# Weight hi/lo split and its handshakes reworked to half-unit granularity across the DMA, scalar, gpsimd and tensor queues

A Trainium2 kernel in raw Bass, reviewed for correctness before it was run.

## The reference

~~~python
import jax, jax.numpy as jnp
from jax import lax
import numpy as np
D_MODEL = 1024
BATCH = 1
SEQ = 512
DEPTH = 2
DIL_GROUPS = ((128, 1), (512, 4), (2048, 16))
N_GROUPS = 3
A_HEADS = 8
A_HEAD_DIM = 64
A_WIDTH = N_GROUPS * A_HEADS * A_HEAD_DIM
A_OUT = A_HEADS * A_HEAD_DIM
ROT_DIM = A_HEAD_DIM // 4
ROPE_THETA = 500000.0
ATT_BLOCK = 128
NEG_INF = -1e30
R_HEADS = 4
R_KEY_DIM = 128
R_VAL_DIM = 256
R_QK = R_HEADS * R_KEY_DIM
R_V = R_HEADS * R_VAL_DIM
R_CHUNK = 128
R_ROT_BASE = 10000.0
D_FF = 4 * D_MODEL
NORM_EPS = 1e-6
_SIZES = (A_WIDTH, A_WIDTH, A_WIDTH, R_QK, R_QK, R_V, R_V, D_MODEL, D_MODEL)
D_IN = sum(_SIZES)
SPLIT_POINTS = tuple(sum(_SIZES[:i + 1]) for i in range(len(_SIZES) - 1))
kernel_name = "dilated_attn_retention_gated_hybrid"
def rmsnorm(x, g):
    xf = x.astype(jnp.float32)
    y = xf * lax.rsqrt(jnp.mean(xf * xf, axis=-1, keepdims=True) + NORM_EPS)
    return (y * g.astype(jnp.float32)).astype(x.dtype)
def rotary(x, pos, rot_dim, base):
    half = rot_dim // 2
    inv = 1.0 / (base ** (jnp.arange(half, dtype=jnp.float32) / half))
    ang = pos.astype(jnp.float32)[:, None] * inv[None, :]
    cos = jnp.cos(ang)[None, :, None, :]
    sin = jnp.sin(ang)[None, :, None, :]
    xr = x[..., :rot_dim].astype(jnp.float32)
    x1, x2 = xr[..., :half], xr[..., half:]
    rot = jnp.concatenate([x1 * cos - x2 * sin, x1 * sin + x2 * cos], axis=-1).astype(x.dtype)
    return jnp.concatenate([rot, x[..., rot_dim:]], axis=-1)
def dilated_group_attention(q, k, v, window, dilation):
    b, s, h, dh = q.shape
    span = dilation * ATT_BLOCK
    L = -(-s // span) * span
    n_sub = L // dilation
    nb = n_sub // ATT_BLOCK
    reach = window // dilation
    def to_blocks(t):
        t = jnp.pad(t, ((0, 0), (0, L - s), (0, 0), (0, 0)))
        t = t.reshape(b, n_sub, dilation, h, dh).transpose(0, 2, 3, 1, 4)
        return t.reshape(b, dilation, h, nb, ATT_BLOCK, dh)
    def with_prev(t):
        prev = jnp.pad(t, ((0, 0), (0, 0), (0, 0), (1, 0), (0, 0), (0, 0)))[:, :, :, :-1]
        return jnp.concatenate([prev, t], axis=-2)
    qb, kb, vb = to_blocks(q), to_blocks(k), to_blocks(v)
    kk, vv = with_prev(kb), with_prev(vb)
    scores = jnp.einsum('brhnqd,brhnkd->brhnqk', qb, kk).astype(jnp.float32) * (dh ** -0.5)
    qi = jnp.arange(ATT_BLOCK)[:, None]
    kj = jnp.arange(2 * ATT_BLOCK)[None, :]
    dist = qi + ATT_BLOCK - kj
    band = (dist >= 0) & (dist <= reach)
    blk = jnp.arange(nb)[:, None, None]
    mask = band[None] & ((blk > 0) | (kj >= ATT_BLOCK)[None])
    scores = jnp.where(mask, scores, NEG_INF)
    m = jnp.max(scores, axis=-1, keepdims=True)
    p = jnp.exp(scores - m)
    den = jnp.sum(p, axis=-1, keepdims=True)
    out = jnp.einsum('brhnqk,brhnkd->brhnqd', (p / den).astype(v.dtype), vv)
    lse = (m + jnp.log(den))[..., 0]
    def from_blocks(t):
        rest = t.shape[5:]
        t = t.reshape((b, dilation, h, n_sub) + rest)
        t = jnp.moveaxis(t, 3, 1)
        return t.reshape((b, L, h) + rest)[:, :s]
    return from_blocks(out), from_blocks(lse)
def retention(q, k, v):
    b, s, h, dk = q.shape
    dv = v.shape[-1]
    nc = s // R_CHUNK
    C = R_CHUNK
    lg = jnp.log1p(-(2.0 ** (-5.0 - jnp.arange(h, dtype=jnp.float32))))
    def chunks(t, d):
        return t.astype(jnp.float32).reshape(b, nc, C, h, d).transpose(0, 3, 1, 2, 4)
    qc = chunks(q, dk)
    kc = chunks(k, dk) * (dk ** -0.5)
    vc = chunks(v, dv)
    idx = jnp.arange(C, dtype=jnp.float32)
    diff = idx[:, None] - idx[None, :]
    decay = jnp.where(diff >= 0, jnp.exp(diff[None] * lg[:, None, None]), 0.0)
    zeta = jnp.exp((C - 1 - idx)[None, :] * lg[:, None])
    xi = jnp.exp((idx + 1)[None, :] * lg[:, None])
    chunk_decay = jnp.exp(C * lg)[None, :, None, None]
    inner_s = jnp.einsum('bhncd,bhnmd->bhncm', qc, kc) * decay[None, :, None]
    inner = jnp.einsum('bhncm,bhnme->bhnce', inner_s, vc)
    kv = jnp.einsum('bhncd,bhnce->bhnde', kc * zeta[None, :, None, :, None], vc)
    def step(state, kv_i):
        return state * chunk_decay + kv_i, state
    _, prev_states = lax.scan(step, jnp.zeros((b, h, dk, dv), jnp.float32), jnp.moveaxis(kv, 2, 0))
    prev_states = jnp.moveaxis(prev_states, 0, 2)
    cross = jnp.einsum('bhncd,bhnde->bhnce', qc * xi[None, :, None, :, None], prev_states)
    out = inner + cross
    return out.transpose(0, 2, 3, 1, 4).reshape(b, s, h, dv)
def hybrid_layer(x, g_mix, w_in, w_a, w_b, w_o, g_ffn, w_up, w_down):
    b, s, _ = x.shape
    pos = jnp.arange(s)
    hn = rmsnorm(x, g_mix)
    proj = hn @ w_in
    qa, ka, va, qr, kr, vr, gr, ga, gb = jnp.split(proj, SPLIT_POINTS, axis=-1)
    def heads_a(t):
        return t.reshape(b, s, N_GROUPS * A_HEADS, A_HEAD_DIM)
    qa = rotary(heads_a(qa), pos, ROT_DIM, ROPE_THETA).reshape(b, s, N_GROUPS, A_HEADS, A_HEAD_DIM)
    ka = rotary(heads_a(ka), pos, ROT_DIM, ROPE_THETA).reshape(b, s, N_GROUPS, A_HEADS, A_HEAD_DIM)
    va = va.reshape(b, s, N_GROUPS, A_HEADS, A_HEAD_DIM)
    outs, lses = [], []
    for gi, (window, dilation) in enumerate(DIL_GROUPS):
        o, l = dilated_group_attention(qa[:, :, gi], ka[:, :, gi], va[:, :, gi], window, dilation)
        outs.append(o.astype(jnp.float32))
        lses.append(l)
    wts = jax.nn.softmax(jnp.stack(lses, axis=0), axis=0)
    y_a = jnp.sum(wts[..., None] * jnp.stack(outs, axis=0), axis=0).astype(x.dtype)
    y_a = y_a.reshape(b, s, A_OUT) @ w_a
    qr = rotary(qr.reshape(b, s, R_HEADS, R_KEY_DIM), pos, R_KEY_DIM, R_ROT_BASE)
    kr = rotary(kr.reshape(b, s, R_HEADS, R_KEY_DIM), pos, R_KEY_DIM, R_ROT_BASE)
    ret = retention(qr, kr, vr.reshape(b, s, R_HEADS, R_VAL_DIM))
    ret = ret * lax.rsqrt(jnp.mean(ret * ret, axis=-1, keepdims=True) + NORM_EPS)
    y_b = (jax.nn.silu(gr.astype(jnp.float32)) * ret.reshape(b, s, R_V)).astype(x.dtype) @ w_b
    merged = jax.nn.sigmoid(ga) * y_a + jax.nn.sigmoid(gb) * y_b
    x = x + merged @ w_o
    h2 = rmsnorm(x, g_ffn)
    x = x + jnp.square(jax.nn.relu(h2 @ w_up)) @ w_down
    return x
def setup_inputs(seed: int = 0) -> dict:
    key = jax.random.key(seed)
    ks = jax.random.split(key, 10)
    f32 = jnp.float32
    def w(k, shape, fan_in):
        return jax.random.normal(k, shape, f32) * (fan_in ** -0.5)
    def gain(k, shape):
        return 1.0 + 0.05 * jax.random.normal(k, shape, f32)
    return {
        "x": jax.random.normal(ks[0], (BATCH, SEQ, D_MODEL), f32),
        "mix_norm": gain(ks[1], (DEPTH, D_MODEL)),
        "w_in": w(ks[2], (DEPTH, D_MODEL, D_IN), D_MODEL),
        "w_a": w(ks[3], (DEPTH, A_OUT, D_MODEL), A_OUT),
        "w_b": w(ks[4], (DEPTH, R_V, D_MODEL), R_V),
        "w_o": w(ks[5], (DEPTH, D_MODEL, D_MODEL), D_MODEL),
        "ffn_norm": gain(ks[6], (DEPTH, D_MODEL)),
        "w_up": w(ks[7], (DEPTH, D_MODEL, D_FF), D_MODEL),
        "w_down": w(ks[8], (DEPTH, D_FF, D_MODEL), D_FF),
        "final_norm": gain(ks[9], (D_MODEL,)),
    }
def reference(x, mix_norm, w_in, w_a, w_b, w_o, ffn_norm, w_up, w_down, final_norm):
    for layer in range(DEPTH):
        x = hybrid_layer(x, mix_norm[layer], w_in[layer], w_a[layer], w_b[layer], w_o[layer],
                         ffn_norm[layer], w_up[layer], w_down[layer])
    return rmsnorm(x, final_norm)
_drawn_inputs = setup_inputs
def setup_inputs(seed=0):
    import zlib
    import numpy as np
    out = dict(_drawn_inputs(seed))
    spreads = {}
    factors = {}
    for name, (base, spread) in spreads.items():
        noise = np.random.default_rng([zlib.crc32(name.encode()), seed]).standard_normal(out[name].shape)
        drawn = base * np.exp(spread * noise) if base else spread * noise
        out[name] = __import__('jax').numpy.asarray(drawn.astype(out[name].dtype))
    for name, factor in factors.items():
        out[name] = (out[name] * factor).astype(out[name].dtype)
    return out
~~~

## The kernel before

This version passed the check below.

Parts that the change does not touch are left out, as marked.

~~~python
from contextlib import ExitStack
import concourse.bass as bass
from concourse import mybir
P = 128
F32 = mybir.dt.float32
F32R = mybir.dt.float32r
BF16 = mybir.dt.bfloat16
ALU = mybir.AluOpType
ACT = mybir.ActivationFunctionType
EPS = 1e-6
SHUFFLE = [(i + 8 if i < 8 else i - 8) if i < 16 else i for i in range(32)]
UNIT_CREDIT = 2
MM_CREDIT = 4
BANK_CREDIT = 1
def trunk(nc, a):
    S = a["x"].shape[1]
    D = a["x"].shape[2]
    DEPTH = a["w_in"].shape[0]
    KT = D // P
    TB = S // P
    FF = a["w_up"].shape[2]
    GROUPS, PAIRS = 3, 4
    DH = 64
    A_W = GROUPS * PAIRS * P
    RH, RV = 4, 256
    AW = PAIRS * P
    KA = AW // P
    CH = FF // D
    COL_QR = 3 * A_W
    COL_VR = COL_QR + 2 * RH * P
    COL_GR = COL_VR + RH * RV
    COL_GA = COL_GR + RH * RV
    COL_GB = COL_GA + D
    V_U, P_U, G_U, O_U, M_U = 2, 6, 4, 2, 8
    V0 = 0
    P0 = V0 + GROUPS * V_U
    G0 = P0 + PAIRS * P_U
    O0 = G0 + 4 * G_U
    M0 = O0 + 2 * O_U
    LU = M0 + CH * M_U
    LQ = LU - P0
    with ExitStack() as ctx:
        def sb(name, shape, dt):
            return ctx.enter_context(nc.sbuf_tensor(name, shape, dt))
        def ps(name, cols):
            return ctx.enter_context(nc.psum_tensor(name, [P, cols], F32))
        def sem(name):
            return ctx.enter_context(nc.semaphore(name))
        x = sb("x", [P, KT, S], F32)
        h_hi = sb("h_hi", [P, KT, S], F32R)
        h_lo = sb("h_lo", [P, KT, S], F32R)
        raw = [sb(f"w_raw{i}", [P, 2048], F32) for i in range(2)]
        w_hi = [sb(f"w_hi{i}", [P, 2048], F32R) for i in range(2)]
        w_lo = [sb(f"w_lo{i}", [P, 2048], F32R) for i in range(2)]
        tables = sb("tables", [P, 4, S], F32)
        cosA, sinA, cosR, sinR = (tables[:, i, :] for i in range(4))
# ... lines 57 to 62 left out
        ones_r = sb("ones_r", [P, P], F32)
        gains = sb("gains", [P, 2 * DEPTH + 1, KT], F32)
        gain = sb("gain", [P, 2, KT], F32)
        std = sb("std", [P, 2 * TB], F32)
# ... lines 67 to 71 left out
        def at(scope, name, shape, dt):
            off = top.get(scope, zone0)
            n = 2 if dt == BF16 else 4
            for d in shape[1:]:
                n *= d
# ... lines 77 to 84 left out
        ST = at("P", "ST", [P, sum(range(1, TB + 1)) * P], F32)
# ... lines 86 to 134 left out
        landed = [sem(f"landed{i}") for i in range(2)]
        hi_done = sem("hi_done")
        lo_done = sem("lo_done")
        mm_done = sem("mm_done")
        bank_free = [sem(f"bank_free{i}") for i in range(2)]
# ... lines 140 to 196 left out
            return v.rearrange("p (m r) -> p r m", r=4)
        block = ctx.enter_context(nc.Block())
        w_in_t = a["w_in"].rearrange("l (k p) (t c) -> l p k t c", p=P, c=P)
        w_in_u = a["w_in"].rearrange("l (k p) (t c) -> l p k t c", p=P, c=2 * P)
        w_in_v = a["w_in"].rearrange("l (k p) (t c) -> l p k t c", p=P, c=4 * P)
        w_a_u = a["w_a"].rearrange("l (k p) (t c) -> l p k t c", p=P, c=2 * P)
        w_b_u = a["w_b"].rearrange("l (k p) (t c) -> l p k t c", p=P, c=2 * P)
        w_o_u = a["w_o"].rearrange("l (k p) (t c) -> l p k t c", p=P, c=2 * P)
        w_up_u = a["w_up"].rearrange("l (k p) (t c) -> l p k t c", p=P, c=2 * P)
        w_down_u = a["w_down"].rearrange("l (f k p) (t c) -> l p f k t c", p=P, k=KT, c=2 * P)
        @block.sync
        def _(sp):
            sp.dma_start(ident[:], a["ident"]).then_inc(ident_in, 16)
            for i in range(2):
                c = slice(i * D // 2, (i + 1) * D // 2)
                sp.dma_start(x_nat[:, :, c], a["x"].rearrange("b (t p) d -> p (b t) d", p=P)[:, :, c]).then_inc(x_in[i], 16)
            sp.dma_start(gains[:], a["gains"]).then_inc(const_in, 16)
            def load(n, s, halves):
                sp.wait_ge(lo_done, n - 2 + 1 + UNIT_CREDIT)
                for dst, src in halves:
                    sp.dma_start(dst, src).then_inc(landed[s], 16)
            def tiles(s, v, t0, t1):
                d = raw[s][:].rearrange("p (k o c) -> p k o c", o=2, c=P)
                return [(d[:, :, 0, :], v[:, :, t0, :]), (d[:, :, 1, :], v[:, :, t1, :])]
            def cols(s, v, t, kt=KT):
                d = raw[s][:].rearrange("p (k c) -> p k c", k=KT)
                m = kt // 2
                return [(d[:, 0:m, :], v[:, 0:m, t, :]), (d[:, m:kt, :], v[:, m:kt, t, :])]
            with sp.Fori(0, DEPTH) as l:
                with sp.Fori(0, GROUPS) as g:
                    for u in range(V_U):
                        d = raw[u][:].rearrange("p (k c) -> p k c", k=4)
                        load(l * LU + V0 + g * V_U + u, u,
                             [(d[:, m:m + 2, :], w_in_v[l, :, 4 * u + m:4 * u + m + 2, 2 * GROUPS + g, :])
                              for m in (0, 2)])
                sp.wait_ge(rot_out, l * 8 * PAIRS + 1)
                sp.dma_start(tables[:], a["tables"]).then_inc(tables_in, 16)
                with sp.Fori(0, PAIRS) as i:
                    n = l * LU + P0 + i * P_U
                    for g in range(GROUPS):
                        load(n + g, g % 2, tiles(g % 2, w_in_t[l], PAIRS * g + i, PAIRS * (GROUPS + g) + i))
                    load(n + 3, 1, tiles(1, w_in_t[l], COL_QR // P + i, COL_QR // P + RH + i))
                    load(n + 4, 0, cols(0, w_in_u[l], COL_VR // 256 + i))
                    sp.wait_ge(st_out, (l * PAIRS + i) * TB + 1)
                    sp.dma_start(decay[:], a["decay"][i]).then_inc(decay_in, 16)
                    load(n + 5, 1, cols(1, w_in_u[l], COL_GR // 256 + i))
                with sp.Fori(0, 4) as p:
                    n = l * LU + G0 + p * G_U
                    load(n + 0, 0, cols(0, w_in_u[l], COL_GA // 256 + p))
                    load(n + 1, 1, cols(1, w_in_u[l], COL_GB // 256 + p))
                    load(n + 2, 0, cols(0, w_b_u[l], p))
                    load(n + 3, 1, cols(1, w_a_u[l], p, KA))
                with sp.Fori(0, 2) as i:
                    for u in range(O_U):
                        load(l * LU + O0 + i * O_U + u, u, cols(u, w_o_u[l], 2 * i + u))
                with sp.Fori(0, CH) as c:
                    n = l * LU + M0 + c * M_U
                    for u in range(4):
                        load(n + u, u % 2, cols(u % 2, w_up_u[l], 4 * c + u))
                    for u in range(4):
                        load(n + 4 + u, u % 2, cols(u % 2, w_down_u[l, :, c], u))
            sp.wait_ge(lo_done, DEPTH * LU - 1 + UNIT_CREDIT)
            sp.sem_inc(landed[0], 32)
            out_v = a["out"].rearrange("b (t p) d -> (b t) p d", p=P)
            for b in range(TB):
                sp.wait_ge(f_staged, b + 1)
                sp.dma_start(out_v[b], stage[:, b % 2, :]).then_inc(out_done[b % 2], 16)
            for s in out_done:
                sp.wait_ge(s, 16 * TB // 2)
        @block.scalar
        def _(act):
            act.wait_ge(const_set, 4)
            def split_unit(half, n, s):
                act.wait_ge(landed[s], half * 32 + 32)
                act.wait_ge(mm_done, n * 2 - 2 + MM_CREDIT)
                nc.scalar.copy(w_hi[s][:], raw[s][:]).then_inc(hi_done, 1)
            def ahead(l, base, per, i, u):
                k = u + 1
                split_unit(l * (LU // 2) + base // 2 + i * (per // 2) + k // 2, l * LU + base + i * per + k, k % 2)
            def banks(l, base, per, i, u):
                return l * LQ + base - P0 + i * per + u
            def square_and_split(J, k):
                if k >= 2:
                    act.wait_ge(sum_done, J * (KT - 1) + max(k - 2, 1))
                nc.scalar.activation(sq[:, k % 2, :], x[:, k, :], ACT.Square).then_inc(sq_done, 1)
                act.wait_ge(hn_done, J * KT + k + 1)
                nc.scalar.copy(h_hi[:, k, :], hn[:, k % 2, :]).then_inc(h_hi_done, 1)
            def rms(J):
                act.wait_ge(mean_done, J + 1)
                nc.scalar.activation(std[:], rb[:, 0:2 * TB], ACT.Sqrt, bias=eps[:]).then_inc(std_done, 1)
            for k in range(KT):
                act.wait_ge(x_turned, k + 1)
                nc.scalar.copy(x[:, k, :], pj[k % 2][:]).then_inc(x_init, 1)
                if k == 1:
                    act.wait_ge(landed[0], 32)
                    nc.scalar.copy(w_hi[0][:], raw[0][:]).then_inc(hi_done, 1)
                act.wait_ge(x_init, k + 1)
                square_and_split(0, k)
            with act.Fori(0, DEPTH) as l:
                ahead(l, V0, V_U, 0, 0)
                rms(2 * l)
                with act.Fori(0, GROUPS - 1) as g:
                    ahead(l, V0, V_U, g, 1)
                    ahead(l, V0, V_U, g, 2)
                ahead(l, V0, V_U, GROUPS - 1, 1)
                with act.Fori(0, PAIRS) as i:
                    J = l * PAIRS + i
                    n = l * LU + P0 + i * P_U
                    q = banks(l, P0, P_U, i, 0)
                    def tile(u, o):
                        act.wait_ge(mm_done, (n + u) * 2 + o + 1 + MM_CREDIT)
                    def rot_in(u, o):
                        t = 2 * u + o
                        tile(u, o)
                        act.wait_ge(rot_out, J * 8 + t + 1)
                        if u < GROUPS:
                            nc.scalar.copy(rot[0][:], pj[o][:]).then_inc(bank_free[o], 1)
                        else:
                            nc.scalar.copy(rot[0][:], pj[o][:])
                            nc.scalar.copy(swp[0:64, :], pj[o][64:128, :])
                            nc.scalar.copy(swp[64:128, :], pj[o][0:64, :]).then_inc(bank_free[o], 1)
                    def exp(b):
                        act.wait_ge(att_masked, J * 8 + b + 1)
# ... lines 320 to 322 left out
                    def probT_out(b):
                        act.wait_ge(att_turned, J * 8 + b + 1)
                        if b >= 1:
                            act.wait_ge(att_pv, J * 8 + b)
                        nc.scalar.copy(probT[:], pt[:, 0:S + 2 * P]).then_inc(att_probT, 1)
                    for u in range(GROUPS):
                        ahead(l, P0, P_U, i, u)
# ... lines 330 to 344 left out
                    def vR_out(o):
                        tile(4, o)
                        if o == 0:
                            act.wait_ge(ret_mm, J * 2 + 1 + 1)
                        for half in range(2):
                            b = 2 * o + half
                            mm = nc.scalar.activation(vR[:, b, :], pj[o][:, half * RV:(half + 1) * RV], ACT.Copy,
                                                      scale=rstd[:, b:b + 1])
                        mm.then_inc(bank_free[o], 1)
# ... lines 354 to 379 left out
                def split_z(ks):
                    for k in ks:
                        nc.scalar.copy(z_hi[:, k, :], z[:, k, :]).then_inc(split_hi, 1)
                def gate(p, u, o):
                    act.wait_ge(bank_free[o], l * LQ + G0 - P0 + p * G_U + u + 1 + BANK_CREDIT)
# ... lines 385 to 388 left out
                for k in range(KA):
                    nc.scalar.copy(y_hi[:, k, :], yA[:, k, :]).then_inc(split_hi, 1)
                act.wait_ge(z_done, l * KT + KT)
                for u in range(2):
# ... lines 393 to 413 left out
                def relu_out(c, u, o):
                    act.wait_ge(mm_done, (l * LU + M0 + c * M_U + u) * 2 + o + 1 + MM_CREDIT)
                    nc.scalar.activation(relu[:, o, :], pj[o][:], ACT.Relu).then_inc(bank_free[o], 1)
                def u_split(c, u, o):
                    t = 2 * u + o if u < 8 else 8 + o
                    act.wait_ge(relu2_done, (l * CH + c) * 8 + t + 1)
                    nc.scalar.copy(u_hi[:, t % 8, :], relu2[:, o, :]).then_inc(u_hi_done, 1)
                def up(c, u):
                    ahead(l, M0, M_U, c, u)
# ... lines 423 to 439 left out
                for u in (4, 5, 6, 7):
                    ahead(l, M0, M_U, CH - 1, u)
                    for o in range(2):
                        added(u, o, l * LQ + M0 - P0 + (CH - 1) * M_U + u + 1)
                        square_and_split(2 * l + 2, 2 * (u - 4) + o)
            rms(2 * DEPTH)
            for b in range(TB):
                act.wait_ge(rstd_done, 2 * DEPTH + 1)
                act.wait_ge(f_turned, b + 1)
                if b >= 2:
                    act.wait_ge(out_done[b % 2], 16 * (b // 2))
                nc.scalar.activation(stage[:, b % 2, :], (sc, pt)[b % 2][:], ACT.Copy,
                                     scale=rstd[:, b:b + 1]).then_inc(f_staged, 1)
        @block.gpsimd
        def _(pool):
            nc.gpsimd.memset(ones[:], 1.0).then_inc(const_set, 1)
            nc.gpsimd.memset(inv_d[:], 1.0 / D).then_inc(const_set, 1)
            nc.gpsimd.memset(ones_r[:], 1.0 / RV).then_inc(const_set, 1)
            nc.gpsimd.memset(eps[:], EPS).then_inc(const_set, 1)
            pool.sem_inc(lo_done, UNIT_CREDIT)
            def lo(n, s):
                pool.wait_ge(hi_done, n + 1)
                nc.gpsimd.tensor_tensor(w_lo[s][:], raw[s][:], w_hi[s][:], ALU.subtract).then_inc(lo_done, 1)
            lo(0, 0)
            pool.dma_start(mask_in[:], a["mask"]).then_inc(mask_landed, 16)
            with pool.Fori(0, DEPTH) as l:
                with pool.Fori(0, GROUPS) as g:
                    for u in range(V_U):
                        lo(l * LU + V0 + g * V_U + u + 1, (u + 1) % 2)
                with pool.Fori(0, PAIRS) as i:
                    J = l * PAIRS + i
                    n = l * LU + P0 + i * P_U
                    q = l * LQ + i * P_U
                    for u in range(P_U):
                        lo(n + u + 1, (u + 1) % 2)
                        for o in range(2 if u < 4 else 0):
                            pool.wait_ge(bank_free[o], q + u + 1 + BANK_CREDIT)
                            pool.wait_ge(rot_out, J * 8 + 2 * u + o + 1)
                            pool.wait_ge(tables_done, l + 1)
                            nc.gpsimd.tensor_tensor(rcos[:], rot[0][:], cosA if u < 3 else cosR,
                                                    ALU.mult).then_inc(rot_cos, 1)
                with pool.Fori(0, (LU - G0) // 2) as j:
                    for u in range(2):
                        lo(l * LU + G0 + 2 * j + u + 1, (u + 1) % 2)
        @block.vector
        def _(dve):
# ... lines 486 to 493 left out
            def scale_and_split(J, k, g):
                if k >= 2:
                    dve.wait_ge(h_ready, J * KT + k - 1)
                nc.vector.tensor_scalar(hn[:, k % 2, :], x[:, k, :], g[:, k:k + 1], None,
                                        ALU.mult).then_inc(hn_done, 1)
                if k >= 1:
                    dve.wait_ge(sq_done, J * KT + k + 1)
                    if k > 1:
                        dve.wait_ge(sum_done, J * (KT - 1) + k - 1)
                    nc.vector.tensor_tensor(ssum[:], sq[:, 0, :] if k == 1 else ssum[:], sq[:, k % 2, :],
                                            ALU.add).then_inc(sum_done, 1)
                dve.wait_ge(h_hi_done, J * KT + k + 1)
                nc.vector.tensor_tensor(h_lo[:, k, :], hn[:, k % 2, :], h_hi[:, k, :],
                                        ALU.subtract).then_inc(h_ready, 1)
            def rms(J, squared=False):
                dve.wait_ge(std_done, J + 1)
                nc.vector.reciprocal(rstd[:], std[:]).then_inc(rstd_done, 1)
                dve.wait_ge(rstd_done, J + 1)
                for b in range(TB):
                    r = rstd[:, b:b + 1]
                    mm = nc.vector.tensor_scalar(diag[:, b, :], ident[:], r, r if squared else None, ALU.mult,
                                                 ALU.mult if squared else ALU.bypass)
                mm.then_inc(diag_done, 1)
            def rms_spread(J):
# ... lines 518 to 528 left out
            with dve.Fori(0, DEPTH) as l:
                nc.vector.tensor_scalar(gain[:].rearrange("p w k -> p (w k)"),
                                        gains[:, bass.ds(l * 2 + 1, 2), :].rearrange("p w k -> p (w k)"), 1.0, None,
                                        ALU.mult).then_inc(gain_set, 1)
                rms(2 * l)
                with dve.Fori(0, GROUPS) as g:
                    J = l * GROUPS + g
                    for b in range(TB):
                        if b < TB - 1:
                            dve.wait_ge(v_done, J * (TB - 1) + b + 1)
                        else:
                            dve.wait_ge(mm_done, (l * LU + V0 + g * V_U + 2) * 2 + MM_CREDIT)
                        nc.vector.tensor_scalar(vA[:, b, bass.ds(g * 512, 512)], vbank[b],
                                                rstd[:, TB + b:TB + b + 1], None, ALU.mult).then_inc(v_out, 1)
                rms_spread(2 * l)
                dve.wait_ge(tables_in, l * 16 + 16)
# ... lines 545 to 547 left out
                with dve.Fori(0, PAIRS) as i:
                    J = l * PAIRS + i
# ... lines 550 to 581 left out
                    def y_block(b):
# ... lines 583 to 587 left out
                        nc.vector.tensor_scalar(ysb[:, b // 2, c:c + DH],
                                                yo[:, (b // 2) * P + c:(b // 2) * P + c + DH],
                                                rden[:, b:b + 1], None, ALU.mult).then_inc(att_y, 1)
                    def st_decayed(j):
                        dve.wait_ge(st_mm, J * TB + j + 1)
# ... lines 593 to 597 left out
                    def ret_copy(e):
                        dve.wait_ge(ret_mm, J * 2 + e + 1 + 2)
                        nc.vector.tensor_scalar(z[:, bass.ds(2 * i + e, 1), :].rearrange("p k s -> p (k s)"),
                                                rb[:], 1.0, None, ALU.mult).then_inc(ret_out, 1)
                    def gate_scale(o):
                        dve.wait_ge(mm_done, (n + 5) * 2 + o + 1 + MM_CREDIT)
# ... lines 604 to 632 left out
                    nc.vector.tensor_scalar(
                        yA[:, bass.ds(i, 1), :].rearrange("p k (m r) -> p (k m) r", r=4),
                        yo[:].rearrange("p (r m) -> p m r", r=4), 1.0, None, ALU.mult).then_inc(y_out, 1)
                    silu_gate(1)
                    dve.wait_ge(ret_std, J + 1 + 1)
# ... lines 638 to 646 left out
                def split(k, lo_, src, hi_, count):
                    dve.wait_ge(split_hi, l * (KT + KA) + count + 1)
                    nc.vector.tensor_tensor(lo_[:, k, :], src[:, k, :], hi_[:, k, :],
                                            ALU.subtract).then_inc(split_done, 1)
                def gate(p, u, o):
                    dve.wait_ge(mm_done, (l * LU + G0 + p * G_U + u) * 2 + o + 1 + MM_CREDIT)
                    dve.wait_ge(m_ready, (l * 4 + p) * 2 + o + 1)
                    nc.vector.tensor_tensor((sA, sB)[u][:, o, :], pj[o][:], rstd_all[:],
                                            ALU.mult).then_inc(bank_free[o], 1)
                def merge(p):
                    J = l * 4 + p
# ... lines 658 to 668 left out
                    for o in range(2):
# ... lines 670 to 674 left out
                        dve.wait_ge(merged, J * 2 + o + 1)
                        nc.vector.tensor_scalar(mh, sA[:, o, :], 1.0, None, ALU.mult).then_inc(m_hi_done, 1)
                        dve.wait_ge(m_hi_done, J * 2 + o + 1)
                        nc.vector.tensor_tensor(ml, sA[:, o, :], mh, ALU.subtract).then_inc(m_ready, 1)
                for k in range(KA):
                    split(k, y_lo, yA, y_hi, k)
# ... lines 681 to 695 left out
                for u in range(4):
                    for o in range(2):
                        x_add(l * LU + O0 + u, 2 * u + o, o)
                        dve.wait_ge(bank_free[o], l * LQ + O0 - P0 + u + 1 + BANK_CREDIT)
                        scale_and_split(2 * l + 1, 2 * u + o, gain[:, 0, :])
                def relu_square(c, u, o):
                    t = 2 * u + o if u < 8 else 8 + o
                    dve.wait_ge(bank_free[o], l * LQ + M0 - P0 + c * M_U + u + 1 + BANK_CREDIT)
                    nc.vector.tensor_tensor(relu2[:, o, :], relu[:, o, :], rstd_all[:], ALU.mult).then_inc(relu_scaled, 1)
# ... lines 705 to 708 left out
                    nc.vector.tensor_tensor(u_lo[:, t % 8, :], relu2[:, o, :], u_hi[:, t % 8, :],
                                            ALU.subtract).then_inc(u_ready, 1)
                rms(2 * l + 1, squared=True)
                rms_spread(2 * l + 1)
                for o in range(2):
                    relu_square(0, 0, o)
                with dve.Fori(0, CH - 1) as c:
                    for u in (1, 2, 3, 4, 5, 6, 7, 8):
                        for o in range(2):
                            if 4 <= u < 8:
                                x_add(l * LU + M0 + c * M_U + u, 2 * (u - 4) + o, o)
                            else:
                                relu_square(c, u, o)
                for u in (1, 2, 3):
                    for o in range(2):
                        relu_square(CH - 1, u, o)
                for u in (4, 5, 6, 7):
                    for o in range(2):
                        t = 2 * (u - 4) + o
                        x_add(l * LU + M0 + (CH - 1) * M_U + u, t, o)
                        dve.wait_ge(bank_free[o], l * LQ + M0 - P0 + (CH - 1) * M_U + u + 1 + BANK_CREDIT)
                        scale_and_split(2 * l + 2, t, gain[:, 1, :])
            for k in range(KT):
                nc.vector.tensor_scalar(x[:, k, :], x[:, k, :], gains[:, 2 * DEPTH, k:k + 1], None,
                                        ALU.mult).then_inc(f_done, 1)
            dve.wait_ge(std_done, 2 * DEPTH + 1)
            nc.vector.reciprocal(rstd[:], std[:]).then_inc(rstd_done, 1)
        @block.tensor
        def _(pe):
# ... lines 738 to 745 left out
                    pe.wait_ge(x_init, k - 1)
                for b in range(TB):
                    last = nc.tensor.transpose(pj[k % 2][:, b * P:(b + 1) * P], x_nat[:, b, k * P:(k + 1) * P],
                                               ident[:])
                last.then_inc(x_turned, 1)
            def mean(J):
                pe.wait_ge(sum_done, (J + 1) * (KT - 1))
                for b in range(TB):
                    nc.tensor.matmul(rb[:, b:b + 1], ssum[:, b * P:(b + 1) * P], inv_d[:], start=True, stop=True)
                for b in range(TB):
                    mm = nc.tensor.matmul(rb[:, TB + b:TB + b + 1], by_residue(ssum[:])[:, b], inv_d[:],
                                          start=True, stop=True)
                mm.then_inc(mean_done, 1)
            def spread(J):
                pe.wait_ge(diag_done, J + 1)
                for b in range(TB):
                    mm = nc.tensor.matmul(rb[:, b * P:(b + 1) * P], ones[:], diag[:, b, :], start=True, stop=True)
                mm.then_inc(spread_done, 1)
            def weights(n):
                pe.wait_ge(lo_done, n + 1 + UNIT_CREDIT)
            def three(out, s, wc, acts, first, last):
                nc.tensor.matmul(out, w_hi[s][:, wc], acts[0], start=first, stop=False)
                nc.tensor.matmul(out, w_hi[s][:, wc], acts[1], start=False, stop=False)
                return nc.tensor.matmul(out, w_lo[s][:, wc], acts[0], start=False, stop=last)
            def tile_half(s, o, acts, ks, kt=KT, ready=None):
                for k in ks:
                    if ready:
                        ready(k)
                    mm = three(pj[o][:], s, slice(k * 256 + o * P, k * 256 + o * P + P),
                               (acts[0][:, k, :], acts[1][:, k, :]), k == 0, k == kt - 1)
                if ks[-1] == kt - 1:
                    mm.then_inc(mm_done, 1)
            def unit(n, q, s, acts, kt=KT, ready=None, behind=(None, None)):
                weights(n)
                for o in range(2):
                    pe.wait_ge(bank_free[o], q + BANK_CREDIT)
                    tile_half(s, o, acts, range(kt), kt, ready if o == 0 else None)
                    if behind[o]:
                        behind[o]()
            h = (h_hi, h_lo)
            with pe.Fori(0, DEPTH) as l:
                def values_half(g, u):
                    weights(l * LU + V0 + g * V_U + u)
                    for kk in range(4):
                        k = 4 * u + kk
                        if isinstance(g, int) and g == 0:
                            pe.wait_ge(h_ready, l * 2 * KT + k + 1)
                        w = slice(kk * 512, kk * 512 + 512)
                        for b in range(TB):
                            if k == 0:
                                pe.wait_ge(v_out, (l * GROUPS + g) * TB + b + 1)
                            hh, hl = by_residue(h_hi[:, k, :])[:, b], by_residue(h_lo[:, k, :])[:, b]
                            nc.tensor.matmul(vbank[b], hh, w_hi[u][:, w], start=(k == 0), stop=False)
                            nc.tensor.matmul(vbank[b], hh, w_lo[u][:, w], start=False, stop=False)
                            mm = nc.tensor.matmul(vbank[b], hl, w_hi[u][:, w], start=False, stop=(k == KT - 1))
                            if k == KT - 1 and b < TB - 1:
                                mm.then_inc(v_done, 1)
                    mm.then_inc(mm_done, 2)
                values_half(0, 0)
                for k in range(4, KT):
                    pe.wait_ge(h_ready, l * 2 * KT + k + 1)
                mean(2 * l)
                with pe.Fori(0, GROUPS - 1) as g:
# ... lines 809 to 812 left out
                with pe.Fori(0, PAIRS) as i:
                    J = l * PAIRS + i
                    n = l * LU + P0 + i * P_U
                    q = l * LQ + i * P_U
                    off = [[pe.snap(i * P + (g * AW + hh * DH)) for hh in range(2)] for g in range(GROUPS)]
                    def scores(b):
                        r, rows = b // 2, slice((b % 2) * DH, (b % 2) * DH + DH)
                        if b == 0:
                            pe.wait_ge(rot_out, J * 8 + 6 + 1)
                            pe.wait_ge(v_out, l * GROUPS * TB + (GROUPS + 1) * TB)
                        else:
                            pe.wait_ge(att_masked, J * 8 + b)
                        Q = slice(r * P, r * P + P)
# ... lines 826 to 836 left out
                    def values(b):
                        r, hh = b // 2, b % 2
                        out = yo[:, r * P + hh * DH:r * P + hh * DH + DH]
                        if b == 0:
                            pe.wait_ge(y_out, J + 1)
                        else:
                            pe.wait_ge(att_y, J * 8 + b)
                        pe.wait_ge(att_probT, J * 8 + b + 1)
                        for j in range(TB + 2):
                            blk, g = (j, 0) if j < TB else (r, j - TB + 1)
                            mm = nc.tensor.matmul(out, probT[:, j * P:(j + 1) * P],
                                                  vA[:, blk, bass.ds(off[g][hh], DH)],
                                                  start=(j == 0), stop=(j == TB + 1))
                        mm.then_inc(att_pv, 1)
                    def st(j):
                        if j == 0:
                            pe.wait_ge(rot_out, J * 8 + 8 + 1)
                            pe.wait_ge(ret_std, J + 1)
                            pe.wait_ge(rstd_all_done, 2 * l + 1)
                        else:
                            pe.wait_ge(st_out, J * TB + j + 1)
                        nc.tensor.matmul(rb[:, 0:S - j * P], qkR[:, 1, j * P:(j + 1) * P], qkR[:, 0, j * P:S],
                                         start=True, stop=True).then_inc(st_mm, 1)
                    def ret(e):
                        if e == 0:
                            pe.wait_ge(st_out, J * TB + TB + 1)
                            for o in range(2):
                                pe.wait_ge(bank_free[o], q + 5 + BANK_CREDIT)
                        else:
                            pe.wait_ge(ret_out, J * 2 + 1)
                            pe.wait_ge(ret_sq, J * 2 + 1)
                        for j in range(TB):
                            w = S - j * P
                            mm = nc.tensor.matmul(rb[:, j * P:S], vR[:, j, e * P:(e + 1) * P],
                                                  ST[:, st0[j]:st0[j] + w], start=(j == 0), stop=(j == TB - 1))
                        mm.then_inc(ret_mm, 1)
                    for u in range(GROUPS):
                        unit(n + u, q + u, u % 2, h)
                    for s in range(12):
                        u, o, half = 3 + s // 4, s // 2 % 2, s % 2
                        sl = u % 2
                        if s % 4 == 0:
                            weights(n + u)
                        if half == 0:
                            pe.wait_ge(bank_free[o], q + u + BANK_CREDIT)
                        if u != 4:
                            tile_half(sl, o, h, range(4 * half, 4 * half + 4))
                        else:
                            b = 2 * o + half
                            out = pj[o][:, half * RV:(half + 1) * RV]
                            for k in range(KT):
                                w = slice(k * 256, k * 256 + 256)
                                hh, hl = h_hi[:, k, b * P:(b + 1) * P], h_lo[:, k, b * P:(b + 1) * P]
                                nc.tensor.matmul(out, hh, w_hi[sl][:, w], start=(k == 0), stop=False)
                                nc.tensor.matmul(out, hh, w_lo[sl][:, w], start=False, stop=False)
                                mm = nc.tensor.matmul(out, hl, w_hi[sl][:, w], start=False, stop=(k == KT - 1))
                            if half == 1:
                                mm.then_inc(mm_done, 1)
                        if 3 <= s < 11:
                            values(s - 3)
                        if 2 <= s < 10:
# ... lines 898 to 911 left out
                with pe.Fori(0, 4) as p:
                    n = l * LU + G0 + p * G_U
                    q = l * LQ + G0 - P0 + p * G_U
                    unit(n, q, 0, h)
# ... lines 916 to 918 left out
                for u in range(4):
                    unit(l * LU + O0 + u, l * LQ + O0 - P0 + u, u % 2, (m_hi, m_lo), KT,
                         (lambda k: pe.wait_ge(m_ready, l * KT + k + 1 + 2)) if u == 0 else None)
                def mlp(c, us, ready=None, behind=(None, None)):
                    n = l * LU + M0 + c * M_U
                    q = l * LQ + M0 - P0 + c * M_U
                    for u in us:
                        acts = h if u < 4 or u == 8 else (u_hi, u_lo)
                        wait_u = lambda k: pe.wait_ge(u_ready, (l * CH + c) * 8 + k + 1)
                        unit(n + u, q + u, u % 2, acts, KT, wait_u if u == 4 else ready, behind)
                mlp(0, (0,), lambda k: pe.wait_ge(h_ready, l * 2 * KT + KT + k + 1),
                    (lambda: mean(2 * l + 1), lambda: spread(2 * l + 1)))
                with pe.Fori(0, CH - 1) as c:
                    mlp(c, range(1, 9))
                mlp(CH - 1, range(1, 8))
            mean(2 * DEPTH)
            for b in range(TB):
                if b == 0:
# ... lines 937 to 942 left out
def constants(S, D):
    import numpy as np
    f = np.float32
    pos = np.arange(S, dtype=f)
    def tables(half, base):
        inv = (f(1.0) / (f(base) ** (np.arange(half, dtype=f) / f(half)))).astype(f)
        ang = (pos[None, :] * inv[:, None]).astype(f)
        return np.cos(ang).astype(f), np.sin(ang).astype(f)
    cosA, sinA = np.ones((P, S), f), np.zeros((P, S), f)
# ... lines 952 to 957 left out
    lg = np.log1p(-(f(2.0) ** (f(-5.0) - np.arange(4, dtype=f)))).astype(f)
    diff = (np.arange(S)[None, :] - np.arange(P)[:, None]).astype(f)
    decay = np.exp(np.maximum(diff, f(0))[:, None, :] * lg[None, :, None])
    decay = (np.where(diff[:, None, :] >= 0, decay, f(0)) * f(P ** -0.5)).astype(f)
# ... lines 962 to 973 left out
_INS = ["x", "w_in", "w_a", "w_b", "w_o", "w_up", "w_down"]
def kernel(**inputs):
# ... lines 976 to 986 left out
    for name, v in arrays.items():
        feeds[f"in_{name}"] = v
        aps[name] = nc.dram_tensor(f"in_{name}", v.shape, mybir.dt.from_np(v.dtype), kind="ExternalInput").ap()
    aps["out"] = nc.dram_tensor("out_x", shape, F32, kind="ExternalOutput").ap()
# ... lines 991 to 994 left out
~~~

## The change

Each 2048-column weight unit is split into its high and low parts as two 1024-column pieces, so the tensor engine can start on the first half of a unit while the second half is still being split. `hi_done` and `lo_done` now count two per unit, and `UNIT_CREDIT` doubles to match. The loader still refills a raw buffer only after both halves of its previous unit have been consumed. The tensor engine waits per half where its k order follows the column order, and on the whole unit where it does not.

~~~diff
--- before.py
+++ after.py
@@ -7,10 +7,11 @@
 BF16 = mybir.dt.bfloat16
 ALU = mybir.AluOpType
 ACT = mybir.ActivationFunctionType
 EPS = 1e-6
+HALVES = (slice(0, 1024), slice(1024, 2048))
 SHUFFLE = [(i + 8 if i < 8 else i - 8) if i < 16 else i for i in range(32)]
-UNIT_CREDIT = 2
+UNIT_CREDIT = 4
 MM_CREDIT = 4
 BANK_CREDIT = 1
 def trunk(nc, a):
     S = a["x"].shape[1]
@@ -211,9 +212,9 @@
                 c = slice(i * D // 2, (i + 1) * D // 2)
                 sp.dma_start(x_nat[:, :, c], a["x"].rearrange("b (t p) d -> p (b t) d", p=P)[:, :, c]).then_inc(x_in[i], 16)
             sp.dma_start(gains[:], a["gains"]).then_inc(const_in, 16)
             def load(n, s, halves):
-                sp.wait_ge(lo_done, n - 2 + 1 + UNIT_CREDIT)
+                sp.wait_ge(lo_done, (n - 1) * 2 + UNIT_CREDIT)
                 for dst, src in halves:
                     sp.dma_start(dst, src).then_inc(landed[s], 16)
             def tiles(s, v, t0, t1):
                 d = raw[s][:].rearrange("p (k o c) -> p k o c", o=2, c=P)
@@ -254,9 +255,9 @@
                     for u in range(4):
                         load(n + u, u % 2, cols(u % 2, w_up_u[l], 4 * c + u))
                     for u in range(4):
                         load(n + 4 + u, u % 2, cols(u % 2, w_down_u[l, :, c], u))
-            sp.wait_ge(lo_done, DEPTH * LU - 1 + UNIT_CREDIT)
+            sp.wait_ge(lo_done, (DEPTH * LU - 1) * 2 + UNIT_CREDIT)
             sp.sem_inc(landed[0], 32)
             out_v = a["out"].rearrange("b (t p) d -> (b t) p d", p=P)
             for b in range(TB):
                 sp.wait_ge(f_staged, b + 1)
@@ -265,12 +266,15 @@
                 sp.wait_ge(s, 16 * TB // 2)
         @block.scalar
         def _(act):
             act.wait_ge(const_set, 4)
+            def hi_halves(s):
+                for c in HALVES:
+                    nc.scalar.copy(w_hi[s][:, c], raw[s][:, c]).then_inc(hi_done, 1)
             def split_unit(half, n, s):
                 act.wait_ge(landed[s], half * 32 + 32)
                 act.wait_ge(mm_done, n * 2 - 2 + MM_CREDIT)
-                nc.scalar.copy(w_hi[s][:], raw[s][:]).then_inc(hi_done, 1)
+                hi_halves(s)
             def ahead(l, base, per, i, u):
                 k = u + 1
                 split_unit(l * (LU // 2) + base // 2 + i * (per // 2) + k // 2, l * LU + base + i * per + k, k % 2)
             def banks(l, base, per, i, u):
@@ -288,9 +292,9 @@
                 act.wait_ge(x_turned, k + 1)
                 nc.scalar.copy(x[:, k, :], pj[k % 2][:]).then_inc(x_init, 1)
                 if k == 1:
                     act.wait_ge(landed[0], 32)
-                    nc.scalar.copy(w_hi[0][:], raw[0][:]).then_inc(hi_done, 1)
+                    hi_halves(0)
                 act.wait_ge(x_init, k + 1)
                 square_and_split(0, k)
             with act.Fori(0, DEPTH) as l:
                 ahead(l, V0, V_U, 0, 0)
@@ -457,10 +461,12 @@
             nc.gpsimd.memset(ones_r[:], 1.0 / RV).then_inc(const_set, 1)
             nc.gpsimd.memset(eps[:], EPS).then_inc(const_set, 1)
             pool.sem_inc(lo_done, UNIT_CREDIT)
             def lo(n, s):
-                pool.wait_ge(hi_done, n + 1)
-                nc.gpsimd.tensor_tensor(w_lo[s][:], raw[s][:], w_hi[s][:], ALU.subtract).then_inc(lo_done, 1)
+                for i, c in enumerate(HALVES):
+                    pool.wait_ge(hi_done, n * 2 + i + 1)
+                    nc.gpsimd.tensor_tensor(w_lo[s][:, c], raw[s][:, c], w_hi[s][:, c],
+                                            ALU.subtract).then_inc(lo_done, 1)
             lo(0, 0)
             pool.dma_start(mask_in[:], a["mask"]).then_inc(mask_landed, 16)
             with pool.Fori(0, DEPTH) as l:
                 with pool.Fori(0, GROUPS) as g:
@@ -760,10 +766,10 @@
                 pe.wait_ge(diag_done, J + 1)
                 for b in range(TB):
                     mm = nc.tensor.matmul(rb[:, b * P:(b + 1) * P], ones[:], diag[:, b, :], start=True, stop=True)
                 mm.then_inc(spread_done, 1)
-            def weights(n):
-                pe.wait_ge(lo_done, n + 1 + UNIT_CREDIT)
+            def weights(n, half=1):
+                pe.wait_ge(lo_done, n * 2 + half + 1 + UNIT_CREDIT)
             def three(out, s, wc, acts, first, last):
                 nc.tensor.matmul(out, w_hi[s][:, wc], acts[0], start=first, stop=False)
                 nc.tensor.matmul(out, w_hi[s][:, wc], acts[1], start=False, stop=False)
                 return nc.tensor.matmul(out, w_lo[s][:, wc], acts[0], start=False, stop=last)
@@ -775,19 +781,26 @@
                                (acts[0][:, k, :], acts[1][:, k, :]), k == 0, k == kt - 1)
                 if ks[-1] == kt - 1:
                     mm.then_inc(mm_done, 1)
             def unit(n, q, s, acts, kt=KT, ready=None, behind=(None, None)):
-                weights(n)
+                def first(k):
+                    if k % (KT // 2) == 0:
+                        weights(n, k // (KT // 2))
+                    if ready:
+                        ready(k)
                 for o in range(2):
                     pe.wait_ge(bank_free[o], q + BANK_CREDIT)
-                    tile_half(s, o, acts, range(kt), kt, ready if o == 0 else None)
+                    if o == 1 and kt < KT:
+                        weights(n)
+                    tile_half(s, o, acts, range(kt), kt, first if o == 0 else None)
                     if behind[o]:
                         behind[o]()
             h = (h_hi, h_lo)
             with pe.Fori(0, DEPTH) as l:
                 def values_half(g, u):
-                    weights(l * LU + V0 + g * V_U + u)
                     for kk in range(4):
+                        if kk % 2 == 0:
+                            weights(l * LU + V0 + g * V_U + u, kk // 2)
                         k = 4 * u + kk
                         if isinstance(g, int) and g == 0:
                             pe.wait_ge(h_ready, l * 2 * KT + k + 1)
                         w = slice(kk * 512, kk * 512 + 512)
@@ -875,9 +888,11 @@
                     for s in range(12):
                         u, o, half = 3 + s // 4, s // 2 % 2, s % 2
                         sl = u % 2
                         if s % 4 == 0:
-                            weights(n + u)
+                            weights(n + u, 1 if u == 4 else 0)
+                        if s % 4 == 1 and u != 4:
+                            weights(n + u, 1)
                         if half == 0:
                             pe.wait_ge(bank_free[o], q + u + BANK_CREDIT)
                         if u != 4:
                             tile_half(sl, o, h, range(4 * half, 4 * half + 4))
~~~

## The check

The check is the build for the chip, then a run in the instruction-level simulator with its race detector on. The run must end, and the outputs must be finite and agree with the reference within bounds. The ways it can end:

A. it passes
B. a data race: two accesses to the same memory (SBUF, PSUM or DRAM) that nothing orders, a PSUM bank conflict among them
C. a semaphore race: a wait that different increments can meet, or an increment or clear that is not ordered with a wait and can change what the wait sees
D. deadlock or hang: instructions wait on each other for ever, whether the build finds the cycle, the simulator stops, or the run times out
E. NaN or inf turns up in an output or on the way
F. wrong values: finite, but they differ from the reference by more than the check allows
G. a read of memory that was never written or still holds another tile's data, or an access out of bounds
H. the build refuses the kernel: no space, an operand or instruction that the hardware rules do not allow, or a check of the builder such as low-precision accumulation
I. the chip stops the program with an error

## The review, before the run

**Counts on `lo_done`.** The pool adds 4 once, then 2 per unit.
- `load` waits `(n - 1) * 2 + UNIT_CREDIT`, which is 2n+2. That gives 2 for n=0 and 4 for n=1, both met by the credit. It gives 6 for n=2, which is both halves of unit 0. In general it means units 0..n-2 are complete, as before.
- `weights(n, half)` waits 2n+half+5. For unit 0 that is 5, then 6, exactly the first and second subtract.
- The tail waits `(DEPTH * LU - 1) * 2 + 4`. LU = 6+24+16+4+32 = 82, so 163 units are done before `sp.sem_inc(landed[0], 32)` releases the extra unit 164, the same point as before. The final value is 334, about what `mm_done` already reaches.

**Counts on `hi_done`.** Both producers, `split_unit` and the prologue's `if k == 1`, go through `hi_halves`, which adds two. The pool waits `n * 2 + i + 1`. The scalar engine is the only incrementer and works in order, so each value names one half.

**`raw[s]`.** It is written by DMA and read by ACT and Pool. Refill waits for both subtracts of unit n-2, and each subtract waits for its own copy, so both readers are covered.

**`w_hi[s]`, `w_lo[s]`.** Before overwriting, ACT waits `mm_done >= n * 2 - 2 + MM_CREDIT`, so unit n-2 is finished on PE. Pool also reads `w_hi`, so PE must have waited for half 1 of a unit before that unit's last `mm_done`:
- In `values_half`, kk=2 waits for half 1 before `then_inc(mm_done, 2)`.
- In full `unit` calls, `first(4)` waits for half 1.
- In the twelve-step loop, u=3 and u=5 wait for half 1 at `s % 4 == 1`, and u=4 waits for it at once.
- The `w_a` unit has kt = KA = 4, so `first` only reaches half 0. Without another wait, ACT could overwrite `w_hi[1][:, 1024:]` while Pool still reads it. `if o == 1 and kt < KT: weights(n)` closes this before the second `mm_done` increment.

**Column mapping.**
- Tile units place k at `k * 256`, so k 0..3 lie in columns 0..1023 and k 4..7 above. `k % (KT // 2) == 0` matches this.
- Value units use `kk * 512`, so kk 0,1 are half 0 and kk 2,3 are half 1; `kk // 2` matches.
- In the twelve-step loop, `range(4 * half, 4 * half + 4)` with o=0 uses half 0 at s%4=0 and half 1 at s%4=1. Steps 2 and 3 run after both.
- The `vR` unit walks all k in its first step and so waits for half 1 first.

**Lost ordering.** A wait on half 0 still follows all the compute that ACT and Pool issued before that unit's split. Only the second copy and second subtract drop out, and these touch only `raw`, `w_hi` and `w_lo`.

**Deadlock.** In `unit` the `bank_free` wait now precedes `weights`. Both conditions were already needed before the first matmul and the semaphores only grow, so order does not matter. The producer of half 1 needs `mm_done` of unit n-2, nothing from unit n's half-0 matmuls.

**Numerics and PSUM.** The copy and subtract are elementwise, and the order of the three matmuls and their start/stop flags is unchanged. The unused second half of the `w_a` unit holds earlier landed weights, so it is finite and initialised.

**Build.** `HALVES` slices are static and in range, and `i` inside `lo` is local. No semaphore or buffer is added. `(n - 1) * 2` passes through -2 at n=0; the old `n - 2 + 1` also went negative, and 32-bit wraparound gives the right sum. Extra waits with loop-dependent values add a little register work on PE.

**Least trusted place:** the short `w_a` unit in `unit`, where the matmuls never need half 1. The explicit wait there is in the right position. Unshown lines that wait on `lo_done` directly are the remaining unknown; any that call `weights(n)` get the safe default.

A 0.92, B 0.025, C 0.01, D 0.015, E 0.003, F 0.01, G 0.005, H 0.01, I 0.002.

Forecast: A.

## The result

The version passed the check.

## Which parts matter

Each of these was run through the same check:

- the change without its part at lines 215 to 258 (from `sp.wait_ge(lo_done, n - 2 + 1 + UNIT_CREDIT)`) of the kernel before: failed with a data race ("RaceCondition: Single-core race (core 0) / WRITE(w_raw0) without proper synchronization with prior op READ(w_raw0) which is Pool instruction #11, but this WRITE is only synchronized with Pool instructions through #10. The current op is SDMA packets on HWDGE queue of SP (qSPDynamicHW) engines 0,1,2,3,4,5,6,7,8,9,10,11,12,13,14,15 (#9 on engine 0). / Prior Instruction I-1764 :  PL TensorTensor wait:S[hi_done]>=2 out=[dt.float32r@w_lo0_set+1024:[[2048, 128], [1, 1024]]] in=[dt.float32@w_raw0_set+1024:[[2048, 128], [1, 1024]], dt.float32r@w_hi0_set+1024:[[20")
- the change without its part at lines 292 to 462 (from `nc.scalar.copy(w_hi[0][:], raw[0][:]).then_inc(hi_done, 1)`) of the kernel before: failed with a data race ("RaceCondition: Single-core race (core 0) / READ(w_hi1) without proper synchronization with prior op WRITE(w_hi1) which is Activation instruction #27, but this READ is only synchronized with Activation instructions through #26. / Prior Instruction I-739 : ACT TensorCopy out=[dt.float32r@w_hi1_set+1024:[[2048, 128], [1, 1024]]] in=[dt.float32@w_raw1_set+1024:[[2048, 128], [1, 1024]]]  update:S[hi_done]++1")

## Why

The change holds because the counting waits on `hi_done` and `lo_done` that the diff touches move together to two per unit, and each half-unit reader waits for its own half.

**Raw buffers.** ACT copies and Pool subtracts both read `raw[s]`, and DMA refills it. The new wait `sp.wait_ge(lo_done, (n - 1) * 2 + UNIT_CREDIT)` gives 2·2 − 2 + 4 = 6 for unit 2: the credit of 4 plus both subtracts of unit 0. The old expression `n - 2 + 1 + UNIT_CREDIT` with the credit now 4 gives 5, which the first subtract alone satisfies. The run without that part failed exactly there. The DMA write of `w_raw0` was ordered with Pool only through #10, while #11 is the subtract at column 1024 that waits for `S[hi_done]>=2`, which is the second half of unit 0.

**ACT to Pool.** `hi_halves` increments `hi_done` twice per unit, in the prologue as in `split_unit`, and Pool waits `n * 2 + i + 1`. The run without the prologue and Pool parts kept one prologue copy and whole-unit subtracts waiting for `n + 1`, while `split_unit` still produced halves. Counted out, unit 0 brings `hi_done` to 1 and the first half of unit 1 brings it to 2. The subtract of unit 1 waits for 2 and reads all of `w_hi[1]`. The detector reported a read of `w_hi1` not ordered after the ACT copy at column 1024. The printed message does not name the reader; the count points to that subtract.

**Pool to PE.** `weights(n, half)` waits for 2n + half + 5, so for unit 0 it waits for 5 and 6, the first and second subtract. Each Pool subtract follows its ACT copy, so one wait covers both `w_hi` and `w_lo` of that half. The halves match the layout: 256 columns per k puts k 0 to 3 in the first half, and 512 columns per `kk` puts `kk` 0 and 1 there. The unit with `u == 4` in the twelve-step loop walks every k in its first step, and `weights(n + u, 1 if u == 4 else 0)` waits for the second half there. Waiting for half 0 only would let matmuls read columns above 1024 before they are split; that slip is not run.

**Reuse of the split buffers.** ACT waits `n * 2 - 2 + MM_CREDIT` on `mm_done`, so PE has finished unit n−2. Pool is covered by a second chain. ACT also waits `landed[s]` for unit n; that DMA (for the extra last unit, `sp.sem_inc(landed[0], 32)` in its place) is issued only after `lo_done` shows both subtracts of unit n−2. So Pool's reads of the old `w_hi[s]` are over before ACT overwrites it.

That chain also covers the short `w_a` unit, where the matmuls use only the first half. The line `if o == 1 and kt < KT:` adds a wait there but, by the code, is not the only ordering. Removing it is not run, so whether the detector would accept the chain through the DMA alone is open.

**Values.** The copy and subtract are elementwise, and the order and flags of the matmuls are unchanged. The full run passed the comparison.

The evidence does not settle the tensor-engine parts one by one, since none was removed alone. It also says nothing about whether the finer split is faster.

## On a chip

The check as printed reports no time, and nothing shown tests the trn2 hazard that the Trainium skill's page "VectorE: DVE Perf Modes" describes, in which high-rate semaphore increments from one engine can deadlock another. By the code, this change doubles the increments on `hi_done` and `lo_done`; whether their rate comes near that hazard rests on nothing shown.

## The review in hindsight

The forecast was right. The deciding step was the arithmetic on the loader: "It gives 6 for n=2, which is both halves of unit 0." The run without that part confirms it, because the old expression gives 5 and races with the second subtract. The `hi_done` count, "Both producers, ... go through `hi_halves`, which adds two", is supported by the other run, which left out the prologue and Pool parts together.

One step is flawed. The review says of the `w_a` unit: "Without another wait, ACT could overwrite `w_hi[1][:, 1024:]` while Pool still reads it." It took `mm_done` to be the only guard on ACT's copy. `split_unit` also waits `landed[s]`, and `load` issues that DMA only after both subtracts of the earlier unit, a fact the review had just worked out under `raw[s]`. Following that chain one step further shows that Pool's reads are already ordered before ACT's write. The more general claim that PE must have waited for half 1 before each unit's last `mm_done` is therefore too strong. The error did not affect the forecast, since the extra wait does no harm.

## What to carry to other kernels

When a unit of work is cut into pieces and a semaphore starts counting pieces, recompute every producer, every wait and the initial credit with numbers for the first few units. By the counts, both runs with a part left out failed because a wait in old units was met when only the first half of a unit was done. Check prologue copies as well as the loop body, since one producer that still counts once per unit shifts every later value.
